# A change to a kernel

A Trainium2 kernel in Tile for eight cores. Each change is traced through the code before it is run; then its result is given, and at the end why.

## The reference

~~~python
import math
import jax, jax.numpy as jnp
from jax import lax
import numpy as np
D_MODEL = 1024
BATCH = 1
SEQ = 1024
DEPTH = 1
DEC_BATCH = 1
DEC_SEQ = 4096
PAST_LEN = 128
HEAD_DIM = 64
N_HEADS = 8
KV_HEADS = 2
GROUP = N_HEADS // KV_HEADS
D_ATTN = N_HEADS * HEAD_DIM
D_KV = KV_HEADS * HEAD_DIM
D_CONV = D_MODEL // 2
CONV_GROUPS = 8
D_MIX = D_ATTN + D_CONV
WINDOW = 128
BLOCK = 128
KEY_SPAN = BLOCK + 2 * WINDOW
CONV_K = 31
CONV_PAD = (CONV_K - 1) // 2
PROJ_WIDTH = D_ATTN + 2 * D_KV + D_ATTN + 2 * D_CONV + D_CONV
SPLITS = (D_ATTN, D_ATTN + D_KV, D_ATTN + 2 * D_KV, 2 * D_ATTN + 2 * D_KV,
          2 * D_ATTN + 2 * D_KV + 2 * D_CONV)
EPS = 1e-6
NEG = -1e30
kernel_name = "hymba_swa_conformer_encoder"
def rms_norm(x, g):
    xf = x.astype(jnp.float32)
    y = xf * lax.rsqrt(jnp.mean(xf * xf, axis=-1, keepdims=True) + EPS)
    return (y * g.astype(jnp.float32)).astype(x.dtype)
def layer_norm(x, g, b):
    xf = x.astype(jnp.float32)
    mu = jnp.mean(xf, axis=-1, keepdims=True)
    var = jnp.mean(jnp.square(xf - mu), axis=-1, keepdims=True)
    y = (xf - mu) * lax.rsqrt(var + EPS)
    return (y * g.astype(jnp.float32) + b.astype(jnp.float32)).astype(x.dtype)
def alibi_slopes(n):
    return jnp.asarray([2.0 ** (-8.0 * (h + 1) / n) for h in range(n)], dtype=jnp.float32)
def windowed_gqa(q, k, v, sink):
    B, L, H, Dh = q.shape
    nblk = L // BLOCK
    qb = q.reshape(B, nblk, BLOCK, KV_HEADS, GROUP, Dh)
    kp = jnp.pad(k, ((0, 0), (WINDOW, WINDOW), (0, 0), (0, 0)))
    vp = jnp.pad(v, ((0, 0), (WINDOW, WINDOW), (0, 0), (0, 0)))
    scale = 1.0 / math.sqrt(Dh)
    slopes = alibi_slopes(N_HEADS).reshape(KV_HEADS, GROUP)[:, :, None, None]
    sk = sink.astype(jnp.float32).reshape(KV_HEADS, GROUP)[:, :, None, None]
    qi_idx = jnp.arange(BLOCK)[:, None]
    kj_idx = jnp.arange(KEY_SPAN)[None, :]
    dist = qi_idx - kj_idx + WINDOW
    adist = jnp.abs(dist)
    bias = -slopes * adist.astype(jnp.float32)
    def one_block(i):
        qi = lax.dynamic_index_in_dim(qb, i, axis=1, keepdims=False)
        ki = lax.dynamic_slice_in_dim(kp, i * BLOCK, KEY_SPAN, axis=1)
        vi = lax.dynamic_slice_in_dim(vp, i * BLOCK, KEY_SPAN, axis=1)
        s = jnp.einsum('bqkgd,bskd->bkgqs', qi, ki,
                       preferred_element_type=jnp.float32) * scale + bias
        key_pos = i * BLOCK - WINDOW + kj_idx
        valid = (adist <= WINDOW) & (key_pos >= 0) & (key_pos < L)
        s = jnp.where(valid, s, NEG)
        m = jnp.maximum(jnp.max(s, axis=-1, keepdims=True), sk)
        p = jnp.exp(s - m)
        denom = jnp.sum(p, axis=-1, keepdims=True) + jnp.exp(sk - m)
        w = (p / denom).astype(v.dtype)
        return jnp.einsum('bkgqs,bskd->bqkgd', w, vi)
    out = lax.map(one_block, jnp.arange(nblk))
    return jnp.transpose(out, (1, 0, 2, 3, 4, 5)).reshape(B, L, H * Dh)
def conformer_conv(u, dw_w, dw_b, ln_g, ln_b):
    val, gate = jnp.split(u, 2, axis=-1)
    h = val * jax.nn.sigmoid(gate)
    h = lax.conv_general_dilated(h, dw_w[:, None, :], window_strides=(1,),
                                 padding=[(CONV_PAD, CONV_PAD)],
                                 dimension_numbers=('NWC', 'WIO', 'NWC'),
                                 feature_group_count=D_CONV) + dw_b
    h = layer_norm(h, ln_g, ln_b)
    return jax.nn.silu(h)
def hybrid_layer(x, norm_g, w_in, sink, dw_w, dw_b, ln_g, ln_b, w_out):
    B, L, _ = x.shape
    h = rms_norm(x, norm_g)
    proj = h @ w_in
    q, k, v, g_attn, u_conv, g_conv = jnp.split(proj, SPLITS, axis=-1)
    q = q.reshape(B, L, N_HEADS, HEAD_DIM)
    k = k.reshape(B, L, KV_HEADS, HEAD_DIM)
    v = v.reshape(B, L, KV_HEADS, HEAD_DIM)
    attn = windowed_gqa(q, k, v, sink)
    conv = conformer_conv(u_conv, dw_w, dw_b, ln_g, ln_b)
    mix = jnp.concatenate([attn * jax.nn.silu(g_attn),
                           conv * jax.nn.silu(g_conv)], axis=-1)
    return x + mix @ w_out
def trunk(x, norm_g, w_in, attn_sink, dw_w, dw_b, conv_ln_g, conv_ln_b, w_out, final_g):
    for l in range(DEPTH):
        x = hybrid_layer(x, norm_g[l], w_in[l], attn_sink[l], dw_w[l], dw_b[l],
                         conv_ln_g[l], conv_ln_b[l], w_out[l])
    return rms_norm(x, final_g)
def setup_float32(seed: int = 0) -> dict:
    key = jax.random.key(0)
    ks = jax.random.split(key, 12)
    f32 = jnp.float32
    x_prompt = jax.random.normal(ks[0], (BATCH, SEQ, D_MODEL), f32)
    x_sample = jax.random.normal(ks[1], (DEC_BATCH, DEC_SEQ, D_MODEL), f32)
    norm_g = 1.0 + 0.02 * jax.random.normal(ks[2], (DEPTH, D_MODEL), f32)
    w_in = jax.random.normal(ks[3], (DEPTH, D_MODEL, PROJ_WIDTH), f32) * D_MODEL ** -0.5
    attn_sink = 0.5 * jax.random.normal(ks[4], (DEPTH, N_HEADS), f32)
    dw_w = jax.random.normal(ks[5], (DEPTH, CONV_K, D_CONV), f32) * CONV_K ** -0.5
    dw_b = 0.02 * jax.random.normal(ks[6], (DEPTH, D_CONV), f32)
    conv_ln_g = 1.0 + 0.02 * jax.random.normal(ks[7], (DEPTH, D_CONV), f32)
    conv_ln_b = 0.02 * jax.random.normal(ks[8], (DEPTH, D_CONV), f32)
    w_out = jax.random.normal(ks[9], (DEPTH, D_MIX, D_MODEL), f32) * D_MIX ** -0.5
    final_g = 1.0 + 0.02 * jax.random.normal(ks[10], (D_MODEL,), f32)
    return {"x_prompt": x_prompt, "x_sample": x_sample, "norm_g": norm_g, "w_in": w_in,
            "attn_sink": attn_sink, "dw_w": dw_w, "dw_b": dw_b, "conv_ln_g": conv_ln_g,
            "conv_ln_b": conv_ln_b, "w_out": w_out, "final_g": final_g}
def reference_float32(x_prompt, x_sample, norm_g, w_in, attn_sink, dw_w, dw_b, conv_ln_g, conv_ln_b,
              w_out, final_g):
    y_prompt = trunk(x_prompt, norm_g, w_in, attn_sink, dw_w, dw_b, conv_ln_g, conv_ln_b,
                     w_out, final_g)
    y_sample = trunk(x_sample, norm_g, w_in, attn_sink, dw_w, dw_b, conv_ln_g, conv_ln_b,
                     w_out, final_g)
    return (y_prompt, y_sample)
_drawn_inputs = setup_float32
def setup_float32(seed=0):
    import zlib
    import numpy as np
    out = dict(_drawn_inputs(seed))
    spreads = {}
    factors = {'norm_g': 6.787,
     'attn_sink': 8.0,
     'dw_b': 18.662,
     'conv_ln_g': 34.932,
     'conv_ln_b': 35.617,
     'final_g': 8.497}
    for name, (base, spread) in spreads.items():
        noise = np.random.default_rng([zlib.crc32(name.encode()), seed]).standard_normal(out[name].shape)
        drawn = base * np.exp(spread * noise) if base else spread * noise
        out[name] = __import__('jax').numpy.asarray(drawn.astype(out[name].dtype))
    for name, factor in factors.items():
        out[name] = (out[name] * factor).astype(out[name].dtype)
    return out
def setup_inputs():
    return {k: jnp.asarray(v).astype(jnp.bfloat16) for k, v in setup_float32(0).items()}
def reference(**inputs):
    out = reference_float32(**{k: v.astype(jnp.float32) for k, v in inputs.items()})
    return jax.tree.map(lambda v: v.astype(jnp.bfloat16), out)
~~~

## The kernel

This version passes the check below.

~~~python
import numpy as np
from concourse import bass, mybir
from concourse.libnrt import PhysicalAddress
from concourse.replica_groups import get_dma_mask_from_physical, logical_to_physical_core_id
BF = mybir.dt.bfloat16
F32 = mybir.dt.float32
ACT = mybir.ActivationFunctionType
ALU = mybir.AluOpType
D = 1024
NB = 5
T = NB * 128
EPS = 1e-6
SEG = (0, 544)
PADT = 704
GROUPS = [list(range(8))]
def input_shard_spec():
    ax = ("core_a", "core_b", "hbm")
    return {"x_prompt": (None, ax, None), "x_sample": (None, ax, None)}
def _tables():
    q = np.arange(128)[:, None]
    j = np.arange(384)[None, :]
    dist = np.abs(q - j + 128)
    far = np.where(dist <= 128, dist, 1e33).astype(np.float32)
    stack = (np.arange(128)[:, None] % 32 == np.arange(32)[None, :]).astype(np.float32)
    ident = np.eye(128, dtype=np.float32)
    edge = np.zeros((8, 2), np.float32)
    edge[0, 0] = 1e33
    edge[7, 1] = 1e33
    return ident, far, stack, edge
def kernel(tc, ins, outs):
    nc = tc.nc
    V, G, A, PE, SP = nc.vector, nc.gpsimd, nc.scalar, nc.tensor, nc.sync
    ident_np, far_np, stack_np, edge_np = _tables()
    ident_d = nc.inline_tensor(ident_np, "k_ident")
    far_d = nc.inline_tensor(far_np, "k_far")
    stack_d = nc.inline_tensor(stack_np, "k_stack")
    edge_d = nc.inline_tensor(edge_np, "k_edge")
    w_in = ins["w_in"][0]
    w_out_d = ins["w_out"][0]
    pid = nc.partition_id()
    from contextlib import ExitStack
    from itertools import chain, repeat
    with ExitStack() as top:
        a = top.enter_context(tc.sbuf_pool(name="a", bufs=1))
        ov = top.enter_context(tc.sbuf_pool(name="ov", bufs=1))
        wk = top.enter_context(tc.sbuf_pool(name="wk", bufs=2))
        psum = top.enter_context(tc.psum_pool(name="ps", bufs=2))
        top.enter_context(tc.manual_schedule(engines={nc.gpsimd.engine}))
        x = a.tile([128, NB, D], BF, name="x")
        mixT = a.tile([128, 8, T], BF, name="mixT")
        w_out = a.tile([128, 8, D], BF, name="w_out")
        fg = a.tile([128, D], BF, name="fg")
        ident = a.tile([128, 128], BF, name="ident")
        mhalf = a.tile([128, 8], F32, name="mhalf")
        gate = a.tile([128, 8, T], BF, name="gate")
        qT = a.tile([128, 4, T], BF, name="qT")
        kv = a.tile([128, 2, 9, 128], BF, name="kv")
        def over(shape, dt, name, offset):
            return ov.tile(shape, dt, name=name, offset=offset)
        h2 = over([128, 4, PADT], BF, "h2", 97792)
        hT = over([128, 8, T], BF, "hT", 75264)
        identf = over([128, 128], F32, "identf", 74752)
        kvr = over([128, 10, 768], BF, "kvr", 54272)
        her = over([128, 10, 256], BF, "her", 16384)
        dw = over([32, 512], BF, "dw", 72704)
        V.memset(dw[:], 0.0)
        A.dma_start(out=identf[:], in_=ident_d[:, :])
        ng = a.tile([128, 8], BF, name="ng")
        G.dma_start(out=ng[:], in_=ins["norm_g"][0].rearrange("(k p) -> p k", p=128))
        for tb in range(4):
            SP.dma_start(out=x[:, tb, :], in_=ins["x_sample"][0, tb * 128:(tb + 1) * 128, :])
        SP.dma_start(out=x[:, 4, :], in_=ins["x_prompt"][0])
        w = {}
        offs = {"kv": (512, 256, 16384), "u": (1280, 1024, 0), "ga": (768, 512, 37888), "q": (0, 512, 21504),
                "gc": (2304, 512, 46080)}
        for name, (c0, n, off) in offs.items():
            w[name] = over([128, 8, n], BF, "w_" + name, off)
        pieces = [("q", 0, 512, 4), ("u", 512, 512, 2), ("u", 0, 512, 2), ("ga", 0, 512, 4),
                  ("gc", 0, 512, 8)]
        SP.dma_start(out=w["kv"][:], in_=w_in[:, 512:768].rearrange("(k p) n -> p k n", p=128))
        far = over([128, 384], F32, "far", 69632)
        SP.dma_start(out=far[:], in_=far_d[:, :])
        SP.dma_start(out=dw[0:31, :], in_=ins["dw_w"][0])
        prm = a.tile([128, 3, 4], BF, name="prm")
        for i, nm in enumerate(("dw_b", "conv_ln_g", "conv_ln_b")):
            SP.dma_start(out=prm[:, i, :], in_=ins[nm][0].rearrange("(b p) -> p b", p=128))
        sinkb = a.tile([128, 8], BF, name="sinkb")
        SP.dma_start(out=sinkb[:], in_=ins["attn_sink"][0:1, :].broadcast_to([128, 8]))
        stackf = a.tile([128, 32], F32, name="stackf")
        SP.dma_start(out=stackf[:], in_=stack_d[:, :])
        for name, h, m, kk in pieces:
            c0 = offs[name][0]
            for k in range(0, 8, kk):
                SP.dma_start(out=w[name][:, k:k + kk, h:h + m],
                             in_=w_in[k * 128:(k + kk) * 128, c0 + h:c0 + h + m].rearrange("(k p) n -> p k n", p=128))
        SP.dma_start(out=w_out[:], in_=w_out_d.rearrange("(k p) n -> p k n", p=128))
        V.memset(mhalf[:], -0.5)
        for s in (0, 9):
            V.memset(kvr[:, s, :], 0.0)
        V.memset(h2[:, :, 542:544], 0.0)
        V.memset(h2[:, :, 702:704], 0.0)
        he = a.tile([128, 4, 4, 16], BF, name="he")
        V.memset(he[:], 0.0)
        onesm = a.tile([128, 128], BF, name="onesm")
        V.memset(onesm[:], 1.0 / 512)
        ones1 = a.tile([128, 128], BF, name="ones1")
        V.memset(ones1[:], 1.0)
        V.tensor_copy(ident[:], identf[:])
        ngf = a.tile([128, 8], F32, name="ngf")
        V.tensor_copy(ngf[:], ng[:])
        ss = a.tile([128, NB], F32, name="ss")
        rr = a.tile([128, NB], F32, name="rr")
        kp = psum.tile([128, 512], F32, name="kp", tag="s", bufs=3)
        vp = psum.tile([128, 512], F32, name="vp", tag="s", bufs=3)
        kvp = psum.tile([128, 2, 128], F32, name="kvp", tag="s", bufs=3)
        xn, tp = {}, {}
        def square(tb):
            junk = wk.tile([128, D], BF, name="junk", tag="t1")
            A.activation(junk[:], x[:, tb, :], ACT.Square, scale=1.0 / 32, accum_out=ss[:, tb:tb + 1])
            G.tensor_scalar(ss[:, tb:tb + 1], ss[:, tb:tb + 1], EPS, 0.0, ALU.add, ALU.add)
            G.tensor_tensor(rr[:, tb:tb + 1], ss[:, tb:tb + 1], mhalf[:, 0:1], ALU.pow)
        def normed(tb):
            xn[tb] = wk.tile([128, D], BF, name="xn", tag="t2")
            V.tensor_scalar(xn[tb][:], x[:, tb, :], rr[:, tb:tb + 1], None, ALU.mult)
            tp[tb] = psum.tile([128, 8, 128], BF, name="tp", tag="t")
            for k in range(8):
                PE.transpose(tp[tb][:, k, :], xn[tb][:, k * 128:(k + 1) * 128], ident[:])
        def moved(tb):
            tok = slice(tb * 128, (tb + 1) * 128)
            V.tensor_tensor(hT[:, :, tok], tp[tb][:], ngf[:].unsqueeze(2).broadcast_to([128, 8, 128]), ALU.mult)
        def keys(tb):
            tok = slice(tb * 128, (tb + 1) * 128)
            ko = kp[:, tok] if tb < 4 else kvp[:, 0, :]
            vo = vp[:, tok] if tb < 4 else kvp[:, 1, :]
            for k in range(8):
                PE.matmul(ko, w["kv"][:, k, 0:128], hT[:, k, tok], start=k == 0, stop=k == 7)
            for k in range(8):
                PE.matmul(vo, hT[:, k, tok], w["kv"][:, k, 128:256], start=k == 0, stop=k == 7)
        dve_order = ExitStack()
        dve_order.enter_context(tc.manual_schedule(engines={nc.vector.engine}))
        with tc.manual_schedule(engines={nc.tensor.engine}):
            for tb in range(NB):
                square(tb)
            normed(0)
            normed(1)
            for tb in range(NB):
                moved(tb)
                if tb + 2 < NB:
                    normed(tb + 2)
                keys(tb)
        wq2 = over([128, 8, 4, 2, 64], BF, "wq2", 29696)
        for g in range(2):
            V.tensor_copy(wq2[:, :, :, g, :], w["q"][:, :, g * 256:(g + 1) * 256].rearrange("p k (i n) -> p k i n", i=4))
        A.copy(kv[:, 0, 1:5, :].rearrange("p b t -> p (b t)"), kp[:])
        A.copy(kv[:, 1, 1:5, :].rearrange("p b t -> p (b t)"), vp[:])
        A.copy(kv[:, :, 7, :], kvp[:])
        kve = a.tile([128, 2, 3, 128], BF, name="kve")
        for e, s in enumerate((7, 4, 1)):
            V.tensor_copy(kve[:, :, e, :], kv[:, :, s, :])
        edge = a.tile([128, 2], F32, name="edge")
        G.dma_start(out=edge[:], in_=edge_d[bass.ds(pid, 1), :].broadcast_to([128, 2]))
        G.dma_start(out=fg[:], in_=ins["final_g"][None, :].broadcast_to([128, D]))
        bias = [over([128, 8, 384], BF, "bias0", 85504), over([128, 8, 384], BF, "bias1", 91648),
                a.tile([128, 8, 384], BF, name="bias2"), a.tile([128, 8, 384], BF, name="bias3")]
        def build_bias(v):
            fv = far
            if v:
                fv = over([128, 384], F32, "farv%d" % v, 71168)
                G.tensor_copy(fv[:], far[:])
                if v & 1:
                    G.tensor_scalar(fv[:, 0:128], far[:, 0:128], edge[:, 0:1], 0.0, ALU.add, ALU.add)
                if v & 2:
                    G.tensor_scalar(fv[:, 256:384], far[:, 256:384], edge[:, 1:2], 0.0, ALU.add, ALU.add)
            for h in range(8):
                G.tensor_scalar(bias[v][:, h, :], fv[:], -(2.0 ** -(h + 1)), 0.0, ALU.mult, ALU.add)
        build_bias(0)
        with tc.collective(replica_groups=GROUPS, shared_outs=[kvr[:]], sems=1) as cc:
            inc = cc.remote_dma_broadcast_einops(kvr[:, 1:9, :], kve[:].rearrange("p a b c -> p (a b c)"),
                                                 remote_sem=cc.sems[0], repeat="R p f -> S p R f")
            cc.wait_inc(cc.sems[0], inc, acquire=[kvr[:]])
        prmf = a.tile([128, 3, 4], F32, name="prmf")
        hprm = a.tile([128, 3, 4], F32, name="hprm")
        sink = a.tile([128, 8], F32, name="sink")
        nsink = a.tile([128, 8], F32, name="nsink")
        stack = a.tile([128, 32], BF, name="stack")
        wst = a.tile([128, 16, 8], BF, name="wst")
        wc = a.tile([128, 128, 32], BF, name="wc")
        def params():
            V.tensor_copy(prmf[:], prm[:])
            V.tensor_scalar(hprm[:], prm[:], 0.5, None, ALU.mult)
            V.tensor_copy(sink[:], sinkb[:])
            V.tensor_scalar(nsink[:], sinkb[:], -1.0, None, ALU.mult)
            V.tensor_copy(stack[:], stackf[:])
            dwT = over([32, 16, 32], BF, "dwT", 73728)
            V.transpose(dwT[:].rearrange("p a b -> p (a b)"), dw[:])
            for j in range(4):
                V.tensor_scalar(wst[32 * j:32 * j + 32, :, :], dwT[:, :, j::4], 0.5, None, ALU.mult)
        def build_wc():
            G.tensor_tensor(wc[:], stack[:].unsqueeze(1).broadcast_to([128, 128, 32]),
                            wst[:].rearrange("p a k -> p (a k)").unsqueeze(2).broadcast_to([128, 128, 32]), ALU.mult)
        def banks(tags):
            while True:
                yield from tags
        def proj(wt, c0, big, small, late=False):
            for k in range(8):
                lhsT = wt[:, k, c0:c0 + 128]
                PE.matmul(big, lhsT, hT[:, k, 0:512], start=k == 0, stop=k == 7)
                if not late:
                    PE.matmul(small, lhsT, hT[:, k, 512:640], start=k == 0, stop=k == 7)
                yield
            if late:
                for k in range(8):
                    PE.matmul(small, wt[:, k, c0:c0 + 128], hT[:, k, 512:640], start=k == 0, stop=k == 7)
                yield
        BUFS = {"m": 2, "p": 1, "s": 3, "t": 2}
        def bank(tag):
            return psum.tile([128, 512], F32, name="bk_" + tag, tag=tag, bufs=BUFS[tag])
        def gates(nm, tags):
            pp = bank("p")
            o = 0 if nm == "ga" else 4
            for i in range(4):
                pb = bank(next(tags))
                yield from proj(w[nm], i * 128, pb[:], pp[:, i * 128:(i + 1) * 128], i == 0)
                tg = wk.tile([128, 512], BF, name="tg")
                A.activation(tg[:], pb[:], ACT.Tanh, scale=0.5)
                V.scalar_tensor_tensor(gate[:, o + i, 0:512], tg[:], 1.0, pb[:], ALU.add, ALU.mult)
            tg = wk.tile([128, 512], BF, name="tg")
            A.activation(tg[:], pp[:], ACT.Tanh, scale=0.5)
            V.scalar_tensor_tensor(gate[:, o:o + 4, 512:640], tg[:].rearrange("p (i t) -> p i t", i=4), 1.0,
                                   pp[:].rearrange("p (i t) -> p i t", i=4), ALU.add, ALU.mult)
        def drain(gen):
            for _ in gen:
                pass
        params()
        dve_order.close()
        def queries():
            qp = bank("p")
            for i in range(4):
                qb = bank("m")
                yield from proj(wq2[:].rearrange("p k i g n -> p k (i g n)"), i * 128, qb[:], qp[:, i * 128:(i + 1) * 128])
                A.mul(qT[:, i, 0:512], qb[:], 0.125)
            A.mul(qT[:, :, 512:640], qp[:].rearrange("p (i t) -> p i t", i=4), 0.125)
        bias_of = (bias[1], bias[0], bias[0], bias[2], bias[3])
        def attention(tb, fill, gated=True):
            bt = bias_of[tb]
            fill = iter(fill) if isinstance(fill, tuple) else repeat(fill)
            s0 = tb if tb < 4 else 6
            tok = slice(tb * 128, (tb + 1) * 128)
            nm_ = wk.tile([128, 8], F32, name="nm_")
            sm = wk.tile([128, 8], F32, name="sm")
            av = wk.tile([128, 8, 64], F32, name="av", bufs=1)
            def scores(i):
                ps = []
                for g in range(2):
                    sp_ = psum.tile([128, 384], F32, name="sp_", tag="s", bufs=3)
                    PE.matmul(sp_[:], qT[64 * g:64 * g + 64, i, tok],
                              kv[64 * g:64 * g + 64, 0, s0:s0 + 3, :].rearrange("p a t -> p (a t)"),
                              start=True, stop=True)
                    ps.append(sp_)
                out = []
                for g in range(2):
                    h = 4 * g + i
                    V.tensor_tensor_reduce(ps[g][:], ps[g][:], bt[:, h, :], -1.0, nsink[:, h:h + 1],
                                           ALU.add, ALU.min, nm_[:, h:h + 1])
                    p = wk.tile([128, 384], BF, name="p", bufs=4)
                    A.activation(p[:], ps[g][:], ACT.Exp, bias=nm_[:, h:h + 1], scale=-1.0, accum_out=sm[:, h:h + 1])
                    out.append(p)
                return out
            nxt = scores(0)
            yield next(fill)
            for i in range(4):
                cur = nxt
                if i < 3:
                    nxt = scores(i + 1)
                yield next(fill)
                ptv = psum.tile([128, 512], F32, name="ptv", tag="t", bufs=2)
                pt = ptv[:].bitcast(BF)
                for g in range(2):
                    for kb in range(3):
                        c = (g * 3 + kb) * 128
                        PE.transpose(pt[:, c:c + 128], cur[g][:, kb * 128:(kb + 1) * 128], ident[:])
                pts = wk.tile([128, 2, 3, 128], BF, name="pts")
                (V.tensor_copy if i % 2 else A.copy)(pts[:].rearrange("p g k t -> p (g k t)"), pt[:, 0:768])
                yield next(fill)
                if i == 3:
                    es = wk.tile([128, 8], F32, name="es")
                    V.tensor_tensor(es[:], nm_[:], sink[:], ALU.add)
                    A.activation(es[:], es[:], ACT.Exp)
                    den = wk.tile([128, 8], F32, name="den")
                    V.tensor_tensor(den[:], es[:], sm[:], ALU.add)
                    V.tensor_scalar(den[:], den[:], 0.5, None, ALU.mult)
                    rd = wk.tile([128, 8], F32, name="rd")
                    V.reciprocal(rd[:], den[:])
                for g in range(2):
                    for kb in range(3):
                        PE.matmul(ptv[:, 384 + 64 * g:448 + 64 * g], pts[:, g, kb, :],
                                  kv[:, 1, s0 + kb, 64 * g:64 * g + 64], start=kb == 0, stop=kb == 2)
                A.copy(av[:, i::4, :], ptv[:, 384:512].rearrange("p (g d) -> p g d", g=2))
            ao = wk.tile([128, 8, 64], BF, name="ao")
            V.tensor_tensor(ao[:], av[:], rd[:].unsqueeze(2).broadcast_to([128, 8, 64]), ALU.mult)
            yield 2 * next(fill)
            aoT = psum.tile([128, 4, 128], BF, name="aoT", tag="t", bufs=2)
            for i in range(4):
                PE.transpose(aoT[:, i, :], ao[:].rearrange("p h d -> p (h d)")[:, i * 128:(i + 1) * 128], ident[:])
            if gated:
                V.tensor_tensor(mixT[:, 0:4, tok], aoT[:], gate[:, 0:4, tok], ALU.mult)
            else:
                V.tensor_copy(mixT[:, 0:4, tok], aoT[:])
        hc = over([128, 4, T], BF, "hc", 97792)
        def conv_mm(pb, b, k, src):
            for q in range(4):
                PE.matmul(pb(slice(32 * q, 32 * q + 32)), wc[:, (4 * b + q) * 8 + k, :], src(st[:, b, q, :], 4 * k),
                          start=k == 0, stop=k == 7, tile_position=(0, 32 * q))
        def conv_a():
            for h in range(2):
                pb = bank("m")
                for b in (2 * h, 2 * h + 1):
                    o = b % 2 * 256
                    for k in range(8):
                        conv_mm(lambda r: pb[r, o:o + 256], b, k, lambda s_, c: s_[:, 128 + c:384 + c])
                        yield
                for b in (2 * h, 2 * h + 1):
                    o = b % 2 * 256
                    A.activation(hc[:, b, 0:256], pb[:, o:o + 256], ACT.Identity, bias=prmf[:, 0, b:b + 1])
        def conv_b():
            for b in range(4):
                pb = bank("m")
                for k in range(8):
                    conv_mm(lambda r: pb[r, 0:256].rearrange("p (a t) -> p a t", a=2), b, k,
                            lambda s_, c: s_[:, c:c + 512].rearrange("p (a t) -> p a t", a=4)[:, 0::3, :])
                    yield
                for k in range(8):
                    conv_mm(lambda r: pb[r, 256:384], b, k, lambda s_, c: s_[:, 544 + c:672 + c])
                    if k % 4 == 3:
                        yield
                A.activation(hc[:, b, 256:640], pb[:, 0:384], ACT.Identity, bias=prmf[:, 0, b:b + 1])
        rbs = a.tile([128, T], BF, name="rbs")
        def conv_norm(c0, c1, waits):
            n = c1 - c0
            for _ in range(waits[0]):
                yield
            pn = bank("p")
            for b in range(4):
                PE.matmul(pn[:, 0:n], onesm[:], hc[:, b, c0:c1], start=b == 0, stop=b == 3)
            sq = over([128, 4, n], BF, "sq%d" % c0, 81920)
            for b in range(4):
                V.tensor_tensor(hc[:, b, c0:c1], hc[:, b, c0:c1], pn[:, 0:n], ALU.subtract)
                (A.activation(sq[:, b, :], hc[:, b, c0:c1], ACT.Square) if b % 2 == 0 else
                 G.tensor_tensor(sq[:, b, :], hc[:, b, c0:c1], hc[:, b, c0:c1], ALU.mult))
            for _ in range(waits[1]):
                yield
            nb = n // 128
            for t in range(nb):
                for b in range(4):
                    PE.matmul(pn[:, n + t:n + t + 1], sq[:, b, t * 128:(t + 1) * 128], onesm[:, 0:1],
                              start=b == 0, stop=b == 3)
            ve = wk.tile([128, 8], F32, name="ve")
            V.tensor_scalar(ve[:, 0:nb], pn[:, n:n + nb], EPS, None, ALU.add)
            rs = wk.tile([128, 8], F32, name="rs")
            G.tensor_tensor(rs[:, 0:nb], ve[:, 0:nb], mhalf[:, 0:nb], ALU.pow)
            dg = wk.tile([128, 3, 128], BF, name="dg")
            for t in range(nb):
                V.tensor_scalar(dg[:, t, :], ident[:], rs[:, t:t + 1], None, ALU.mult)
            for _ in range(waits[2]):
                yield
            PE.matmul(pn[:, 0:n], ones1[:], dg[:, 0:nb, :].rearrange("p a t -> p (a t)"), start=True, stop=True)
            A.copy(rbs[:, c0:c1], pn[:, 0:n])
        def conv_out(h0, t0, n):
            z0 = wk.tile([128, 4, n], BF, name="z0", tag="t1")
            tz = wk.tile([128, 4, n], BF, name="tz", tag="t2")
            V.tensor_tensor(z0[:], hc[:, :, h0:h0 + n], rbs[:, h0:h0 + n].unsqueeze(1).broadcast_to([128, 4, n]), ALU.mult)
            for b in range(4):
                A.activation(tz[:, b, :], z0[:, b, :], ACT.Tanh, scale=hprm[:, 1, b:b + 1], bias=hprm[:, 2, b:b + 1])
                V.tensor_scalar(z0[:, b, :], z0[:, b, :], prmf[:, 1, b:b + 1], prmf[:, 2, b:b + 1], ALU.mult, ALU.add)
            for b in (0, 2):
                (G if b else V).tensor_tensor(z0[:, b:b + 2, :], z0[:, b:b + 2, :], gate[:, 4 + b:6 + b, t0:t0 + n], ALU.mult)
                V.scalar_tensor_tensor(mixT[:, 4 + b:6 + b, t0:t0 + n], tz[:, b:b + 2, :], 1.0, z0[:, b:b + 2, :],
                                       ALU.add, ALU.mult)
        ev = {1: (0, "e1"), 2: (16384, "e2"), 0: (32768, "e0"), 3: (49152, "e3"), 4: (65536, "e4")}
        cnt = [0]
        P2P = (1, 2, 0, 3, 4)
        def norm_b():
            yield from conv_norm(256, 640, (3, 11, 9))
            conv_out(256, 0, 128)
            conv_out(384, 384, 256)
        def along(g, h):
            for _ in g:
                next(h, None)
                yield 1
            drain(h)
        last = ExitStack()
        slots = {}
        def open_last():
            for tb in P2P:
                slots[tb] = over([128, 8, D], BF, ev[tb][1], ev[tb][0])
            slots["cc"] = last.enter_context(tc.collective(replica_groups=GROUPS,
                                                           shared_outs=[slots[tb][:] for tb in P2P], sems=2 * len(P2P)))
        def send(tb, o):
            every, cc = slots[tb], slots["cc"]
            for arm in tc.SwitchCoreId([mybir.EngineType.Pool], n=128):
                rank = arm.logical % 8
                root = arm.logical - rank
                dst = [logical_to_physical_core_id(root + r, arm.node_id_4) for r in range(8)]
                to = PhysicalAddress.from_phys(dst[0], node_id=arm.node_id_4)
                masks = [get_dma_mask_from_physical(d, dst[0]) for d in dst]
                if rank == 0:
                    cc.wait_entry_barrier(synchronizes=[every[:]])
                for sem, rows in parts(tb):
                    if rank:
                        cc.remote_dma(every[rows, rank, :], o[rows, :], remote_sem=cc.sems[sem], pid=to.pnc,
                                      routing_id=to.rid, dma_engine_mask=masks[rank])
                    else:
                        cc.wait_inc(cc.sems[sem], sum(m.bit_count() for m in masks[1:]), acquire=[every[rows]])
            return every
        def parts(tb):
            n = 2 * P2P.index(tb)
            return [(n, slice(0, 64)), (n + 1, slice(64, 128))]
        def output(tb, tg="m"):
            n_ = cnt[0] % 2
            cnt[0] += 1
            y = over([128, D], F32, "y%d" % tb, 85504 + 4096 * n_)
            o = over([128, D], BF, "o%d" % tb, 93696 + 2048 * n_)
            s2 = wk.tile([128, 4], F32, name="s2")
            ps = [bank(tg), bank(tg)]
            for k0 in (0, 4):
                for n in range(2):
                    for k in range(k0, k0 + 4):
                        PE.matmul(ps[n][:], mixT[:, k, tb * 128:(tb + 1) * 128], w_out[:, k, n * 512:(n + 1) * 512],
                                  start=k == 0, stop=k == 7)
                        yield
            for n in range(2):
                half = slice(n * 512, (n + 1) * 512)
                V.scalar_tensor_tensor(y[:, half], ps[n][:], 0.25, x[:, tb, half], ALU.mult, ALU.add)
                junk = wk.tile([128, 512], BF, name="junk2")
                A.activation(junk[:], y[:, half], ACT.Square, scale=1.0 / 32, accum_out=s2[:, n:n + 1])
            G.tensor_scalar(s2[:, 2:3], s2[:, 0:1], s2[:, 1:2], EPS, ALU.add, ALU.add)
            G.tensor_tensor(s2[:, 3:4], s2[:, 2:3], mhalf[:, 0:1], ALU.pow)
            V.scalar_tensor_tensor(o[:, 0:512], y[:, 0:512], s2[:, 3:4], fg[:, 0:512], ALU.mult, ALU.mult)
            A.activation(o[:, 512:1024], y[:, 512:1024], ACT.Copy, scale=s2[:, 3:4])
            V.tensor_tensor(o[:, 512:1024], o[:, 512:1024], fg[:, 512:1024], ALU.mult)
            every = send(tb, o)
            if tb < 4:
                dst = outs[1][0].rearrange("(r b p) f -> b p r f", r=8, b=4)[tb]
            else:
                dst = outs[0][0].rearrange("(r p) f -> p r f", r=8)
            SP.dma_start(out=dst[:, 0, :], in_=o[:], cond=pid == 0)
            for _, rows in parts(tb):
                SP.dma_start(out=dst[rows, 1:8, :], in_=every[rows, 1:8, :], cond=pid == 0)
        def mix(main, filler):
            for n in main:
                for _ in range(n):
                    next(filler, None)
        def seq(*gens):
            for g in gens:
                for _ in g:
                    yield 1
        for s in (0, 9):
            V.memset(her[:, s, :], 0.0)
        def conv_in():
            for b in range(4):
                if b % 2 == 0:
                    pp = bank("p")
                    pv = pp[:].rearrange("p (b e t) -> p b e t", b=2, e=2)
                gb, vb = bank("m"), bank("m")
                yield from proj(w["u"], 512 + b * 128, gb[:], pv[:, b % 2, 0, :], b % 2 == 0)
                tg = wk.tile([128, 512], BF, name="tg")
                A.activation(tg[:], gb[:], ACT.Tanh, scale=0.5)
                yield from proj(w["u"], b * 128, vb[:], pv[:, b % 2, 1, :])
                V.scalar_tensor_tensor(h2[:, b, 15:527], tg[:], 1.0, vb[:], ALU.add, ALU.mult)
                if b % 2:
                    tg = wk.tile([128, 512], BF, name="tg")
                    tp_ = tg[:, 0:256].rearrange("p (b t) -> p b t", b=2)
                    A.activation(tp_, pv[:, :, 0, :], ACT.Tanh, scale=0.5)
                    V.scalar_tensor_tensor(h2[:, b - 1:b + 1, 559:687], tp_, 1.0, pv[:, :, 1, :], ALU.add, ALU.mult)
            for e, o in enumerate((559, 15, 687 - 15, 527 - 15)):
                V.tensor_copy(he[:, :, e, 0:15], h2[:, :, o:o + 15])
        top.enter_context(tc.manual_schedule(engines={nc.tensor.engine}))
        f = chain(queries(), conv_in())
        for _ in range(9):
            next(f)
        mix(attention(1, (8, 4, 4, 4, 4, 3, 3, 3, 3, 3), False), f)
        coll = ExitStack()
        cc = coll.enter_context(tc.collective(replica_groups=GROUPS, shared_outs=[her[:]], sems=1))
        build_bias(1)
        kvr6 = kvr[:].rearrange("p s (a e t) -> p s a e t", a=2, e=3)
        G.tensor_copy(kv[:, :, 0, :], kvr6[:, bass.ds(pid, 1), :, 1, :].squeeze(1))
        G.tensor_copy(kv[:, :, 6, :], kvr6[:, bass.ds(pid, 1), :, 0, :].squeeze(1))
        G.tensor_copy(kv[:, :, 5, :], kvr6[:, bass.ds(pid + 2, 1), :, 2, :].squeeze(1))
        G.tensor_copy(kv[:, :, 8, :], kvr6[:, bass.ds(pid + 2, 1), :, 0, :].squeeze(1))
        build_bias(3)
        mix(chain(attention(2, 3, False), attention(0, 3, False)), f)
        drain(f)
        build_wc()
        inc = cc.remote_dma_broadcast_einops(her[:, 1:9, :], he[:].rearrange("p a b c -> p (a b c)"),
                                             remote_sem=cc.sems[0], repeat="R p f -> S p R f")
        cc.wait_inc(cc.sems[0], inc, acquire=[her[:]])
        coll.close()
        her6 = her[:].rearrange("p s (b e t) -> p s b e t", b=4, e=4)
        G.tensor_copy(h2[:, :, 544:559], her6[:, bass.ds(pid, 1), :, 2, 0:15].squeeze(1))
        G.tensor_copy(h2[:, :, 0:15], her6[:, bass.ds(pid, 1), :, 3, 0:15].squeeze(1))
        G.tensor_copy(h2[:, :, 687:702], her6[:, bass.ds(pid + 2, 1), :, 0, 0:15].squeeze(1))
        G.tensor_copy(h2[:, :, 527:542], her6[:, bass.ds(pid + 2, 1), :, 1, 0:15].squeeze(1))
        st = over([128, 4, 4, PADT], BF, "st", 0)
        for q in range(4):
            for j in range(4):
                (SP if j % 2 else G).dma_start(out=st[32 * j:32 * j + 32, :, q, 0:PADT - 3],
                              in_=h2[32 * q:32 * q + 32, :, j:j + PADT - 3])
        build_bias(2)
        f = gates("ga", banks(("m",)))
        mix(attention(4, 3, False), f)
        drain(f)
        for tok in (slice(0, 384), slice(512, 640)):
            G.tensor_tensor(mixT[:, 0:4, tok], mixT[:, 0:4, tok], gate[:, 0:4, tok], ALU.mult)
        f = gates("gc", banks(("m",)))
        mix(attention(3, 3), f)
        drain(f)
        drain(conv_a())
        drain(along(conv_b(), conv_norm(0, 256, (3, 10, 7))))
        conv_out(0, 128, 256)
        open_last()
        drain(along(seq(output(1), output(2, "s")), norm_b()))
        for g in (output(0), output(3, "s"), output(4)):
            drain(g)
        last.close()
~~~

## The check

Each version is built for the chip and then run in the instruction-level simulator with its race detector on. The run must end, and the outputs must be finite and agree with the reference within bounds. A version can fail by a data race, a semaphore race, a deadlock, NaN or inf, wrong values, a read of memory that it has not written, or a refusal by the build. The simulator fills memory that was never written with NaN and refuses most reads of bytes that still belong to an earlier tile. Tile gives a tile its slot at its first write; tiles of one tag take their slots in the order in which the code first writes them, while other ready work may be reordered; a deadlock over slots is found when the kernel is built. The race detector takes semaphore waits and drains, with what follows from them, as order. Queue order serves between TensorE's matmuls and transposes, except in the row-tile case below; on another engine it does not order a compute instruction's write after an earlier compute instruction's read, whatever the distance. It also counts as data races, when nothing orders them, two engines on one PSUM bank and 32-partition quadrant, reads included; two matmuls from different row tiles of one tiling mode into one bank and quadrant; and two Pool instructions in which different Q7 cores both read or both write the same 16 partitions, the cores being counted from each operand's start partition. A wait on an engine's compute instruction covers its earlier compute instructions. Most reads of SBUF or PSUM bytes last written under another tensor's name are refused, padding included.

## Change 1, to the kernel above

~~~diff
--- before.py
+++ after.py
@@ -106,6 +106,8 @@
         ones1 = a.tile([128, 128], BF, name="ones1")
         V.memset(ones1[:], 1.0)
         V.tensor_copy(ident[:], identf[:])
+        ident4 = a.tile([128, 128], BF, name="ident4")
+        V.tensor_scalar(ident4[:], identf[:], 4.0, None, ALU.mult)
         ngf = a.tile([128, 8], F32, name="ngf")
         V.tensor_copy(ngf[:], ng[:])
         ss = a.tile([128, NB], F32, name="ss")
@@ -240,8 +242,9 @@
                 yield from proj(wq2[:].rearrange("p k i g n -> p k (i g n)"), i * 128, qb[:], qp[:, i * 128:(i + 1) * 128])
                 A.mul(qT[:, i, 0:512], qb[:], 0.125)
             A.mul(qT[:, :, 512:640], qp[:].rearrange("p (i t) -> p i t", i=4), 0.125)
+        done, ungated = set(), []
         bias_of = (bias[1], bias[0], bias[0], bias[2], bias[3])
-        def attention(tb, fill, gated=True):
+        def attention(tb, fill):
             bt = bias_of[tb]
             fill = iter(fill) if isinstance(fill, tuple) else repeat(fill)
             s0 = tb if tb < 4 else 6
@@ -302,10 +305,11 @@
             aoT = psum.tile([128, 4, 128], BF, name="aoT", tag="t", bufs=2)
             for i in range(4):
                 PE.transpose(aoT[:, i, :], ao[:].rearrange("p h d -> p (h d)")[:, i * 128:(i + 1) * 128], ident[:])
-            if gated:
+            if "ga" in done:
                 V.tensor_tensor(mixT[:, 0:4, tok], aoT[:], gate[:, 0:4, tok], ALU.mult)
             else:
                 V.tensor_copy(mixT[:, 0:4, tok], aoT[:])
+                ungated.append(tok)
         hc = over([128, 4, T], BF, "hc", 97792)
         def conv_mm(pb, b, k, src):
             for q in range(4):
@@ -416,27 +420,27 @@
             n = 2 * P2P.index(tb)
             return [(n, slice(0, 64)), (n + 1, slice(64, 128))]
         def output(tb, tg="m"):
-            n_ = cnt[0] % 2
+            n_ = cnt[0]
             cnt[0] += 1
-            y = over([128, D], F32, "y%d" % tb, 85504 + 4096 * n_)
-            o = over([128, D], BF, "o%d" % tb, 93696 + 2048 * n_)
+            o = over([128, D], BF, "o%d" % tb, 85504 + 2048 * n_)
             s2 = wk.tile([128, 4], F32, name="s2")
             ps = [bank(tg), bank(tg)]
+            for n in range(2):
+                PE.matmul(ps[n][:], ident4[:], x[:, tb, n * 512:(n + 1) * 512], start=True, stop=False)
+                yield
             for k0 in (0, 4):
                 for n in range(2):
                     for k in range(k0, k0 + 4):
                         PE.matmul(ps[n][:], mixT[:, k, tb * 128:(tb + 1) * 128], w_out[:, k, n * 512:(n + 1) * 512],
-                                  start=k == 0, stop=k == 7)
+                                  start=False, stop=k == 7)
                         yield
             for n in range(2):
-                half = slice(n * 512, (n + 1) * 512)
-                V.scalar_tensor_tensor(y[:, half], ps[n][:], 0.25, x[:, tb, half], ALU.mult, ALU.add)
                 junk = wk.tile([128, 512], BF, name="junk2")
-                A.activation(junk[:], y[:, half], ACT.Square, scale=1.0 / 32, accum_out=s2[:, n:n + 1])
+                A.activation(junk[:], ps[n][:], ACT.Square, scale=0.25 / 32, accum_out=s2[:, n:n + 1])
             G.tensor_scalar(s2[:, 2:3], s2[:, 0:1], s2[:, 1:2], EPS, ALU.add, ALU.add)
             G.tensor_tensor(s2[:, 3:4], s2[:, 2:3], mhalf[:, 0:1], ALU.pow)
-            V.scalar_tensor_tensor(o[:, 0:512], y[:, 0:512], s2[:, 3:4], fg[:, 0:512], ALU.mult, ALU.mult)
-            A.activation(o[:, 512:1024], y[:, 512:1024], ACT.Copy, scale=s2[:, 3:4])
+            V.scalar_tensor_tensor(o[:, 0:512], ps[0][:], s2[:, 3:4], fg[:, 0:512], ALU.mult, ALU.mult)
+            A.activation(o[:, 512:1024], ps[1][:], ACT.Copy, scale=s2[:, 3:4])
             V.tensor_tensor(o[:, 512:1024], o[:, 512:1024], fg[:, 512:1024], ALU.mult)
             every = send(tb, o)
             if tb < 4:
@@ -475,10 +479,6 @@
             for e, o in enumerate((559, 15, 687 - 15, 527 - 15)):
                 V.tensor_copy(he[:, :, e, 0:15], h2[:, :, o:o + 15])
         top.enter_context(tc.manual_schedule(engines={nc.tensor.engine}))
-        f = chain(queries(), conv_in())
-        for _ in range(9):
-            next(f)
-        mix(attention(1, (8, 4, 4, 4, 4, 3, 3, 3, 3, 3), False), f)
         coll = ExitStack()
         cc = coll.enter_context(tc.collective(replica_groups=GROUPS, shared_outs=[her[:]], sems=1))
         build_bias(1)
@@ -488,37 +488,42 @@
         G.tensor_copy(kv[:, :, 5, :], kvr6[:, bass.ds(pid + 2, 1), :, 2, :].squeeze(1))
         G.tensor_copy(kv[:, :, 8, :], kvr6[:, bass.ds(pid + 2, 1), :, 0, :].squeeze(1))
         build_bias(3)
-        mix(chain(attention(2, 3, False), attention(0, 3, False)), f)
-        drain(f)
+        build_bias(2)
         build_wc()
-        inc = cc.remote_dma_broadcast_einops(her[:, 1:9, :], he[:].rearrange("p a b c -> p (a b c)"),
-                                             remote_sem=cc.sems[0], repeat="R p f -> S p R f")
-        cc.wait_inc(cc.sems[0], inc, acquire=[her[:]])
-        coll.close()
-        her6 = her[:].rearrange("p s (b e t) -> p s b e t", b=4, e=4)
-        G.tensor_copy(h2[:, :, 544:559], her6[:, bass.ds(pid, 1), :, 2, 0:15].squeeze(1))
-        G.tensor_copy(h2[:, :, 0:15], her6[:, bass.ds(pid, 1), :, 3, 0:15].squeeze(1))
-        G.tensor_copy(h2[:, :, 687:702], her6[:, bass.ds(pid + 2, 1), :, 0, 0:15].squeeze(1))
-        G.tensor_copy(h2[:, :, 527:542], her6[:, bass.ds(pid + 2, 1), :, 1, 0:15].squeeze(1))
         st = over([128, 4, 4, PADT], BF, "st", 0)
-        for q in range(4):
-            for j in range(4):
-                (SP if j % 2 else G).dma_start(out=st[32 * j:32 * j + 32, :, q, 0:PADT - 3],
-                              in_=h2[32 * q:32 * q + 32, :, j:j + PADT - 3])
-        build_bias(2)
-        f = gates("ga", banks(("m",)))
-        mix(attention(4, 3, False), f)
-        drain(f)
-        for tok in (slice(0, 384), slice(512, 640)):
-            G.tensor_tensor(mixT[:, 0:4, tok], mixT[:, 0:4, tok], gate[:, 0:4, tok], ALU.mult)
-        f = gates("gc", banks(("m",)))
-        mix(attention(3, 3), f)
+        def exchange():
+            inc = cc.remote_dma_broadcast_einops(her[:, 1:9, :], he[:].rearrange("p a b c -> p (a b c)"),
+                                                 remote_sem=cc.sems[0], repeat="R p f -> S p R f")
+            cc.wait_inc(cc.sems[0], inc, acquire=[her[:]])
+            coll.close()
+            her6 = her[:].rearrange("p s (b e t) -> p s b e t", b=4, e=4)
+            G.tensor_copy(h2[:, :, 544:559], her6[:, bass.ds(pid, 1), :, 2, 0:15].squeeze(1))
+            G.tensor_copy(h2[:, :, 0:15], her6[:, bass.ds(pid, 1), :, 3, 0:15].squeeze(1))
+            G.tensor_copy(h2[:, :, 687:702], her6[:, bass.ds(pid + 2, 1), :, 0, 0:15].squeeze(1))
+            G.tensor_copy(h2[:, :, 527:542], her6[:, bass.ds(pid + 2, 1), :, 1, 0:15].squeeze(1))
+            for q in range(4):
+                for j in range(4):
+                    (SP if j % 2 else G).dma_start(out=st[32 * j:32 * j + 32, :, q, 0:PADT - 3],
+                                                   in_=h2[32 * q:32 * q + 32, :, j:j + PADT - 3])
+        def stream():
+            yield from queries()
+            yield from conv_in()
+            exchange()
+            yield from gates("ga", banks(("m",)))
+            done.add("ga")
+            for tok in ungated:
+                G.tensor_tensor(mixT[:, 0:4, tok], mixT[:, 0:4, tok], gate[:, 0:4, tok], ALU.mult)
+            yield from gates("gc", banks(("m",)))
+        f = stream()
+        for _ in range(9):
+            next(f)
+        mix(chain(attention(1, (8, 4, 4, 4, 4, 3, 3, 3, 3, 3)), *(attention(tb, 3) for tb in (2, 0, 4, 3))), f)
         drain(f)
         drain(conv_a())
         drain(along(conv_b(), conv_norm(0, 256, (3, 10, 7))))
         conv_out(0, 128, 256)
         open_last()
         drain(along(seq(output(1), output(2, "s")), norm_b()))
-        for g in (output(0), output(3, "s"), output(4)):
+        for g in (output(0, "t"), output(3), output(4, "s")):
             drain(g)
         last.close()
~~~

### Trace

1. The diff, hunk by hunk.
- H1: a new `ident4` [128,128] BF in pool `a`, written by DVE from `identf` times 4.0.
- H2: adds `done, ungated`; `attention` loses `gated`.
- H3: the choice `if "ga" in done`, and `ungated.append(tok)`.
- H4: `output` drops `y`. `o` moves to 85504 + 2048*n_ with n_ from 0 to 4. One `ident4` matmul opens each PSUM group. Square, the left half and the right half read `ps` directly.
- H5/H6: collective, biases and `build_wc` come before the stream. `exchange()` and both gate passes join one filler. `build_bias(2)` moves forward. The `output` tags become "t", "m", "s".

2. Space, since pool `a` grows by 256 bytes. Bytes per partition, rounded up to 32:
- `a`: x 10240, mixT 10240, w_out 16384, fg 2048, ident 256, mhalf 32, gate 10240, qT 5120, kv 4608, ng/prm/sinkb 96, stackf 128, he 512, onesm and ones1 512, ngf/ss/rr 96, kve 1536, edge 32, bias2 and bias3 12288, prmf/hprm 128, sink/nsink 64, stack 64, wst 256, wc 8192, rbs 1280. That is 84352, and 84608 with `ident4`.
- `ov`: the highest end is h2, 97792 + 5632 = 103424.
- `wk`: t1 4096, t2 4096, tg 2048, nm_/sm 128, av 2048, p 3072, pts 3072, es/den/rd 192, ao 2048, ve/rs 128, dg 1536, s2 64, junk2 2048, together 24576.

The total is 212608. The Trainium skill (SBUF) gives about 208 KiB usable, 212992 bytes. It fits by a few hundred bytes.

3. `ident4` itself. `V.tensor_scalar(ident4[:], identf[:], 4.0, None, ALU.mult)` reads `identf` after its DMA, next to the existing `ident` copy. 4.0 is exact in bf16. `identf` gains a second reader before its bytes are released, and Tile tracks it. Legal.

4. Filler counts. `proj` yields 8, or 9 with `late`. `queries` gives 32. `conv_in` gives 17+16+17+16 = 66. Each `gates` gives 9+8+8+8 = 33. The total is 164. The consumer takes 9, then attention(1) 8+16+12+6 = 42, reaching 51. Each later attention takes 9*3 + 6 = 33, reaching 84 (tb 2), 117 (tb 0), 150 (tb 4) and 183 (tb 3).
- `exchange()` runs at call 99, during attention(0).
- `done.add("ga")` runs at call 132, during attention(4).
- At the ends of tb 1, 2 and 0 (51, 84, 117), "ga" is absent, so `ungated` holds exactly those three.
- At 132 the Pool loop multiplies these. The ends of tb 4 (150) and tb 3 (183) take the gated branch.

Is any block gated twice or never? No: each is covered once, and all of `gate[:, 0:4]` has been traced before call 132.

5. Is qT read before it is written? After nine calls, `A.mul(qT[:, 0, 0:512])` is traced and attention(1) `scores(0)` reads i = 0. The first fill of 8 completes i = 1 at call 17, before `scores(1)`; later fills of 4+4 bring i = 2 at 25 and i = 3 at 33. The 512:640 part is traced by call 33, long before attention(4). Closed.

6. Does the Pool order lead to a cycle? Pool now runs the collective opening, bias 1, the kv edge copies from `kvr`, bias 3, bias 2, `wc`, then `exchange`. The kv edge copies need the first collective, already closed above. `exchange` waits for `he`, which needs `conv_in`. `conv_in` needs PE, ACT and DVE, none of which waits there for anything later on Pool; attention's biases come earlier on Pool. The ungating multiplies follow `exchange` and feed only mixT, read by `output`. No cycle appears.

7. `st` at 0..22528 covers `w_u`, `her` and the start of `w["q"]`. Its `over` call is earlier now, but its first write is in `exchange`, after `conv_in` has read `w_u`, after `coll.close()` and after the four `her6` copies. The slot is given at first write, so the moved call changes nothing. `w_ga` (37888) and `w_gc` (46080) are clear of it.

8. PSUM tags. "p" has one slot: qp, the two `conv_in` banks, ga, gc and the two `pn` of `conv_norm` in turn, each finished before the next first write; gates use `late` for i == 0. "t" is free of attention tiles when `output(0, "t")` comes, and needs two of its two slots. "m" and "s" likewise suffice. Closed.

9. New `o` ranges: o1 85504, o2 87552, o0 89600, o3 91648, o4 93696..95744. They lie over bias0 and bias1, last read in the attentions, and clear of `sq` (ends 84992) and `hc` (97792). Five distinct slots, so no reuse. Closed.

10. Accumulation in `output`. For each n, `PE.matmul(ps[n][:], ident4[:], ..., start=True, stop=False)` opens the bank and the eight mixT matmuls follow with `start=False`. The two groups sit in different banks, so the first clears nothing of the second. The PSUM page's rule of first matmul flagged, rest not, is met. `ps` is read by ACT and DVE, one PSUM input each, with accesses to one bank serialized by Tile.

11. `output` now yields 2 + 16 = 18. In `along`, norm_b's pauses of 3, 11 and 9 end at call 24, inside `output(2)`, and mixT's tokens 128..384 come from the earlier `conv_out(0, 128, 256)`. Pool's `send(1)` falls after norm_b's `rs` pow at call 15, and waits only for other cores' sends of the same block. Closed.

12. Scale of `ps`. What factor does it carry?
- Attention: `den` is halved, so `ao` is twice the attention, and `gate` = (tanh+1)*pb is twice the silu: 4.
- Convolution: (tanh+1)*z0 with the full z0 is twice the silu, times gate 2: 4.
- The residual goes through `ident4`: 4x.

So `ps` = 4y with y = x + mix @ w_out. The removed line confirms it: `V.scalar_tensor_tensor(y[:, half], ps[n][:], 0.25, x...)`.

13. Statistics: `scale=0.25 / 32` on 4y gives (y/32)^2, summed over both halves to mean(y^2). `s2[:, 2:3]` adds EPS, and the pow with -0.5 gives r = 1/sqrt(mean(y^2)+EPS), with no factor of 4.

14. Outputs: `o[:, 0:512]` = `ps[0] * s2[:, 3:4] * fg` = 4y * r * fg. `o[:, 512:1024]` is a Copy of `ps[1]` with scale r, then times fg: again 4y * r * fg. Is the 0.25 anywhere else? `fg` is loaded straight from `final_g`; `mhalf` is -0.5; `send` and the output DMAs only move bytes. Nothing divides. Every element is four times the reference, finite, on every core and block.

15. Weighing. Steps 2 to 11 found no space, order, slot or semaphore fault. Step 14 is certain on every schedule: the Square carries the 0.25 and both uses of `ps` for `o` do not. The forecast is a run that ends, with finite outputs 4 times too large, outside any plausible bound.

Verdict before the run: it gives wrong values (chance of passing: 3 in 100).

### Result

The version gave wrong values.

~~~text
AssertionError: relative error 2.999860e+00 > 2e-2
assert 2.999859677385326 < 0.02
~~~

## Trying a fix

Step 14 found this fault: both halves of `o` keep the factor 4 of `ps`. A result four times the reference has relative error 3, and the message prints 2.999860. The repair must put 0.25 into `s2[:, 3:4]`, which both halves share, so no instruction is added.

~~~diff
--- before.py
+++ after.py
@@ -437,6 +437,6 @@
             for n in range(2):
                 junk = wk.tile([128, 512], BF, name="junk2")
-                A.activation(junk[:], ps[n][:], ACT.Square, scale=0.25 / 32, accum_out=s2[:, n:n + 1])
-            G.tensor_scalar(s2[:, 2:3], s2[:, 0:1], s2[:, 1:2], EPS, ALU.add, ALU.add)
+                A.activation(junk[:], ps[n][:], ACT.Square, scale=1.0 / 32, accum_out=s2[:, n:n + 1])
+            G.tensor_scalar(s2[:, 2:3], s2[:, 0:1], s2[:, 1:2], 16 * EPS, ALU.add, ALU.add)
             G.tensor_tensor(s2[:, 3:4], s2[:, 2:3], mhalf[:, 0:1], ALU.pow)
             V.scalar_tensor_tensor(o[:, 0:512], ps[0][:], s2[:, 3:4], fg[:, 0:512], ALU.mult, ALU.mult)
~~~

The Square of 4y with scale 1/32 sums to 16 times mean(y^2). With 16 * EPS added, the pow of -0.5 gives exactly r / 4, and 4y times r / 4 times `fg` is the reference value. Instructions, tiles, counts and the space total of 212608 stay the same. The remaining risk is a smaller error hidden under the factor of 4; an error so close to 3 makes that unlikely. Chance of passing: 95 in 100.

The patched version passed the check.

The pass confirms the arithmetic of the cause. It cures the fault: both uses of `ps` share the corrected `s2[:, 3:4]`. It adds no order and gives up no part of the change. The cause's "must put 0.25 into `s2[:, 3:4]`" is too strong: a 0.25 applied to each half of `o` would do too. The patched version was not run on a chip, and no run tested the other hunks alone.

## Why change 1 failed

The rule is the arithmetic of the printed code, with the ScalarE page's `func(scale * in + bias)`: the scale of the Square enters the statistic alone, and `ps` itself stays scaled. Before the change, `V.scalar_tensor_tensor(y[:, half], ps[n][:], 0.25, ...)` divided the sum once, and both the Square and `o` read the resulting `y`. A chip would compute the same fourfold output, so it would be harmed (not run).

The trace in hindsight. The forecast was right, for the right cause. Steps 12 to 14 decided it, and they hold.

One detail of step 11 is false, without effect on the verdict: `send(1)` does not make Pool wait for the other cores' sends. `cc.wait_inc` here only declares the coming count, and this core's later accesses to `every` wait for it.

In step 4 one detail is also false, without effect: not all of `gate[:, 0:4]` is traced before call 132. The thirty-third yield of `gates("ga", ...)` is call 131, so the writes of `gate[:, 3, 0:512]` and `gate[:, 0:4, 512:640]` are traced within call 132, but still before `done.add("ga")` and the ungating multiplies.

The filler counts of step 4 recount: 32 + 66 + 33 + 33 = 164, with consumer totals 51, 84, 117, 150 and 183, `exchange()` at call 99 and "ga" done at call 132.

The pass of the patched version, which changes two constants only, bears out the steps on building, slots and deadlock (2, 6, 8 and 9). It also shows that no second fault that this check reports was hidden under the factor. Step 10 rests on Tile's serialization of one bank between engines.

To carry over. When a scaled sum is left in PSUM and its rescaling instruction is removed, follow the factor through both the statistic and the value it normalises: in an RMS norm either both carry the same factor, with EPS multiplied by its square, or the value is rescaled where it is used.
